# A change to a kernel

A Trainium2 kernel in raw Bass. Each change is traced through the code before it is run; then its result is given, and at the end why.

## The inputs

From the reference program:

~~~python
D_MODEL = 1024
BATCH = 1
SEQ = 256
DEPTH = 2
DEC_BATCH = 8
DEC_SEQ = 1
PAST_LEN = 2048
PAGE_SIZE = 128
RWKV_HEADS = 8
RWKV_HEAD_DIM = 64
RWKV_WIDTH = RWKV_HEADS * RWKV_HEAD_DIM
DECAY_LORA = 64
ICLR_LORA = 64
GATE_LORA = 128
GN_EPS = 64e-5
MLA_HEADS = 8
QK_NOPE_DIM = 64
QK_ROPE_DIM = 32
V_HEAD_DIM = 64
MLA_WIDTH = MLA_HEADS * V_HEAD_DIM
Q_LORA = 256
KV_LORA = 128
ROPE_THETA = 10000.0
MLA_SCALE = (QK_NOPE_DIM + QK_ROPE_DIM) ** -0.5
Q_BLOCK = 128
RWKV_PROJ = 3 * RWKV_WIDTH + DECAY_LORA + ICLR_LORA + GATE_LORA
MLA_PROJ = Q_LORA + KV_LORA + QK_ROPE_DIM
IN_PROJ = RWKV_PROJ + MLA_PROJ
MIX_WIDTH = RWKV_WIDTH + MLA_WIDTH
N_MEM = 256
MEM_HEADS = 4
MEM_HEAD_DIM = D_MODEL // MEM_HEADS
D_FF = 2816
RMS_EPS = 1e-6
kernel_name = 'hymba_rwkv7_mla_macaron_step'
~~~

The reference program's inputs, by name, type and shape:

~~~text
x_prompt: float32 [1, 256, 1024]
x_sample: float32 [8, 1, 1024]
cache_ckv: float32 [2, 160, 128, 128]
cache_krope: float32 [2, 160, 128, 32]
state_wkv: float32 [2, 8, 8, 64, 64]
state_shift: float32 [2, 8, 1792]
cache_mem_k: float32 [2, 8, 256, 4, 256]
cache_mem_v: float32 [2, 8, 256, 4, 256]
page_table: int32 [8, 16]
mem_prompt: float32 [1, 256, 1024]
norm_ffn1: float32 [2, 1024]
ffn1_w_gate: float32 [2, 1024, 2816]
ffn1_w_up: float32 [2, 1024, 2816]
ffn1_w_down: float32 [2, 2816, 1024]
norm_mix: float32 [2, 1024]
w_in: float32 [2, 1024, 2208]
shift_mu: float32 [2, 1792]
rwkv_w0: float32 [2, 512]
rwkv_w_up: float32 [2, 64, 512]
rwkv_a0: float32 [2, 512]
rwkv_a_up: float32 [2, 64, 512]
rwkv_g_up: float32 [2, 128, 512]
rwkv_k_k: float32 [2, 512]
rwkv_k_a: float32 [2, 512]
rwkv_r_k: float32 [2, 8, 64]
rwkv_gn_w: float32 [2, 512]
rwkv_gn_b: float32 [2, 512]
mla_q_norm: float32 [2, 256]
mla_w_uq: float32 [2, 256, 768]
mla_kv_norm: float32 [2, 128]
mla_w_uk: float32 [2, 128, 8, 64]
mla_w_uv: float32 [2, 128, 8, 64]
w_out: float32 [2, 1024, 1024]
norm_cross: float32 [2, 1024]
norm_mem: float32 [2, 1024]
mem_w_q: float32 [2, 1024, 1024]
mem_w_k: float32 [2, 1024, 1024]
mem_w_v: float32 [2, 1024, 1024]
mem_w_o: float32 [2, 1024, 1024]
norm_ffn2: float32 [2, 1024]
ffn2_w_gate: float32 [2, 1024, 2816]
ffn2_w_up: float32 [2, 1024, 2816]
ffn2_w_down: float32 [2, 2816, 1024]
norm_final: float32 [1024]
~~~

## The kernel

This version passes the check below. Parts that the changes do not touch are left out, as marked.

~~~python
from contextlib import ExitStack
import numpy as np
import concourse.bass as bass
from concourse import mybir
ALU = mybir.AluOpType
ACT = mybir.ActivationFunctionType
AX = mybir.AxisListType
F32 = mybir.dt.float32
I32 = mybir.dt.int32
P = 128
DEPTH, D, SEQ, NS = 2, 1024, 256, 8
NT = SEQ + NS
KD = D // P
FF = 2816
KF = FF // P
H, HD = 8, 64
NJ = H // 2
RW = 14
NOPE, ROPE, CL = 64, 32, 128
QT = 2
# ... lines 21 to 26 left out
MH, MD, NM = 4, 256, 256
MLA_SCALE = (NOPE + ROPE) ** -0.5
MEM_SCALE = MD ** -0.5
RMS_EPS, GN_EPS = 1e-6, 64e-5
DECAY_C = float(np.exp(-0.5))
NEG = -1e30
VEC = {}
for _name, _tiles in (("ffn1", 8), ("mix", 8), ("cross", 8), ("ffn2", 8), ("mem", 8), ("mu", 14), ("w0", 4),
# ... lines 35 to 37 left out
NV = sum(t for _, t in VEC.values())
# ... lines 39 to 44 left out
SW = {}
for _name, _cols in (("uq_nope", QT * NJ * P), ("uq_rope", QT * 2 * P), ("uk", NJ * CL), ("uv", H * HD),
# ... lines 47 to 53 stand in the diff
    def __init__(self, name, sem, total, where, unit):
        self.name, self.sem, self.unit, self.where = name, sem, unit, where
        self.base, self.per = total
        self.count = {"before": 0, "layer": 0, "after": 0}
    def by(self, instruction, times=1):
        instruction.then_inc(self.sem, self.unit)
        self.count[self.where["phase"]] += times
# ... lines 61 to 63 left out
    def at(self, k):
        phase = self.where["phase"]
        if phase == "before":
            return self.sem, self.unit * k
        if phase == "after":
            return self.sem, self.unit * (self.base + DEPTH * self.per + k)
        return self.sem, self.where["layer"] * (self.unit * self.per) + (k + self.base) * self.unit
# ... lines 71 to 73 left out
    def by(self, instruction):
        self.shared.by(instruction)
        self.place = self.shared.count["layer"]
    def at(self, k):
        return self.shared.at(self.place)
MILESTONES = {
    "tensor_milestones": "ckv_turned qs_ready snew_ready sv_turned so_turned gn_mean bonus_ready gn_var "
                         "gate_up",
    "vector_milestones": "cq_ready ckv_ready kr_ready qs_out kk_raw logw_ready sv_ready state_ready so_ready so_out "
                         "z_cleared rkr_ready centred bonus_out rwkv_mixed memg_ready ms_less_max "
# ... lines 84 to 86 left out
MILESTONE_OF = {name: shared for shared, names in MILESTONES.items() for name in names.split()}
class Chain:
    def __init__(self, engine, done):
        self.engine, self.done = engine, done
    def __call__(self, instruction, signal=None):
        signal = signal or self.done
# ... lines 93 to 95 left out
class Region:
    def __init__(self, tensor, start, end):
        self.tensor, self.at, self.end = tensor, start, end
    def take(self, *dims, parts=P):
        n = int(np.prod(dims))
# ... lines 101 to 108 left out
def build(nc, t, totals):
# ... lines 110 to 112 left out
    def signal(name):
        if name in MILESTONE_OF:
            if name not in milestones:
                milestones[name] = Milestone(signal(MILESTONE_OF[name]), totals.get(name, 1))
            return milestones[name]
        if name not in signals:
            unit = 16 if "loaded" in name or "spread" in name or name == "stored" else 1
            signals[name] = Signal(name, ctx.enter_context(nc.semaphore(name)), totals.get(name, (0, 0)), where, unit)
        return signals[name]
    def sbuf(name, shape, dtype=F32):
        return ctx.enter_context(nc.sbuf_tensor(name, shape, dtype))
    with ctx:
        ctx.enter_context(nc.allow_non_contiguous_dma("small strided pieces"))
        bank = [ctx.enter_context(nc.psum_tensor(f"bank{i}", [P, 512], F32)) for i in range(8)]
        con = sbuf("con", [P, NC_])
        vectors = sbuf("vectors", [P, DEPTH * NV + KD])
        vec = sbuf("vec", [P, NV])
        ones = sbuf("ones", [P, P])
        xT = sbuf("xT", [P, KD, NT])
        hT = sbuf("hT", [P, KD, NT])
        sq = sbuf("sq", [P, KD, NT])
        rstd = sbuf("rstd", [P, NT])
        ring_a = sbuf("ring_a", [P, 2, 2, KD, P])
        ring_b = sbuf("ring_b", [P, 2, KF, P])
# ... lines 137 to 142 stand in the diff
        arena = sbuf("arena", [P, ARENA])
        vec_dram = nc.dram_tensor("sample_vectors", (6, NS, H * HD), F32, kind="Internal").ap()
# ... lines 145 to 149 left out
        def v(name, k=0):
            at, _ = VEC[name]
            return vec[:, at + k:at + k + 1]
        def sw(name, **dims):
            at, n = SW[name]
# ... lines 155 to 160 stand in the diff
        r = Region(arena, 0, ARENA)
        p = r.take(RW, NT)
# ... lines 163 to 227 left out
        S = r.take(32, HD)
# ... lines 229 to 243 left out
        mixT = hT
        r = Region(arena, 0, ARENA)
        memg = r.take(KD, NM)
        KT = r.take(KD, NM)
        V = r.take(2, D)
# ... lines 249 to 252 left out
        mem_k = r.take(2, KD * NM)
        mem_v = r.take(2, 2 * D)
        m_rows = r.take(NS, NM)
# ... lines 256 to 258 left out
        def mm(out, lhsT, rhs, start=True, stop=True):
            return nc.tensor.matmul(out, lhsT, rhs, start=start, stop=stop)
# ... lines 261 to 263 left out
        def wait_apart(engine, *waits):
            for s, value in waits:
                engine.wait_ge(s, value)
            if engine.engine in kept:
                engine.reg_alu(kept[engine.engine], kept[engine.engine], 16 * 3, ALU.bitwise_and)
# ... lines 269 to 275 left out
        def _(sp):
# ... lines 277 to 279 left out
            loaded.by(sp.dma_start(vectors[:], t["vectors"]))
            loaded.by(sp.dma_start(xT[:], t["x"]))
            def ffn(f, layer):
# ... lines 283 to 288 left out
                with sp.Fori(0, KD // 2) as i:
                    for u in range(2):
                        sp.wait_ge(*signal(f"down_used{u}").at(f * (KD // 2) + i))
# ... lines 292 to 299 stand in the diff
                for n in range(C_BLOCKS):
                    sp.wait_ge(*(used(n - C_SLOTS) if n >= C_SLOTS else signal("cross_ready").at(0)))
                    signal(f"block_loaded{n % C_SLOTS}").by(
                        sp.dma_start(ring_c[:, n % C_SLOTS], t["blocks"][layer, n]))
            where["phase"] = "layer"
            with sp.Fori(0, DEPTH) as layer:
                where["layer"] = layer
                ffn(0, layer)
                blocks(layer)
                ffn(1, layer)
        @block.gpsimd
        def _(pool):
            chain = Chain(pool, signal("pool_step"))
            stored = signal("stored")
# ... lines 314 to 324 left out
            with pool.Fori(0, DEPTH) as layer:
                where["layer"] = layer
                wait_apart(pool, signal("mix_added").at(0),
                           signal("cross_added").at(0))
# ... lines 329 to 335 left out
                stored.by(pool.dma_start(t["o_ckv"][layer], ckv))
                stored.by(pool.dma_start(t["o_krope"][layer], kr[0:ROPE, :]))
                wait_apart(pool, signal("shifted").at(RW))
                stored.by(pool.dma_start(t["o_shift"][layer], shift_out))
# ... lines 340 to 343 left out
                for b in range(3, NS):
# ... lines 345 to 352 left out
                    for n in range(6):
                        src = vec_dram[n].rearrange("b (h k) -> (b h) k", h=H)
                        src = src.rearrange("p (o k) -> p o k", o=1).broadcast_to([NS * H, 2, HD])
                        signal("svb_loaded").by(pool.dma_start(svb[:, n, :], src))
                    signal("svb_loaded").by(
                        pool.dma_start(svv, vec_dram[5].rearrange("b (g v) -> (b g) v", v=32)))
                wait_apart(pool, stored.at(3))
                wait_apart(pool, signal("state_ready").at(1))
                stored.by(pool.dma_start(t["o_wkv_s"][layer], S.rearrange("p a b -> p (a b)")))
# ... lines 362 to 366 left out
                wait_apart(pool, stored.at(4))
# ... lines 368 to 376 left out
                                c("lvl", LEVELS)[:, n:n + 1, :].broadcast_to([P, 4, P]), ALU.mult)
                            signal("level_ready").by(ins)
# ... lines 379 to 385 stand in the diff
                        wait_apart(pool, signal("mem_k_used").at(b - 1))
                    signal(f"mem_k_loaded{b % 2}").by(
# ... lines 388 to 396 left out
                wait_apart(pool, signal("kt_out").at(KD))
                stored.by(pool.dma_start(t["o_mem_k"][layer], KT))
# ... lines 399 to 401 left out
                stored.by(pool.dma_start(t["o_mem_v"][layer], V))
                for b in range(2, NS):
                    load_values(b)
                wait_apart(pool, stored.at(7))
            use_register(pool)
            where["phase"] = "after"
            wait_apart(pool, signal("final_ready").at(1))
            stored.by(pool.dma_start(t["y"], hT[:]))
# ... lines 410 to 428 stand in the diff
                        for k in range(KD):
                            last = mm(bank[2 + u][:, 0:NT], ring_a[:, u, 1, k, :], hT[:, k, :], k == 0, k == KD - 1)
                        signal(f"gu_used{u}").by(last, KF // 2)
                wait_apart(pe, *(signal(f"hidden_ready{u}").at((f + 1) * (KF // 2)) for u in range(2)))
                with pe.Fori(0, KD // 2) as i:
                    for u in range(2):
                        at = f * (KD // 2) + i
                        pe.wait_ge(*signal(f"down_loaded{u}").at(at + 1))
                        pe.wait_ge(*signal(f"ffn_added{u}").at(at))
                        for k in range(KF):
                            last = mm(bank[4 + u][:, 0:NT], ring_b[:, u, k, :], hidden[:, k, :], k == 0, k == KF - 1)
                        signal(f"down_used{u}").by(last, KD // 2)
# ... lines 441 to 461 stand in the diff
                            last = mm(bank[4][:, 0:NT], ones[:], sq[:, k, :], k == 0, k == QT - 1)
                        signal("mla_sum_ready").by(last)
                        signal("mla_sum_ready").by(mm(bank[5][:, 0:NT], ones[:], sq[:, QT, :]))
# ... lines 465 to 743 left out
            def chunk(T, cc):
# ... lines 745 to 756 left out
                for j in range(NJ):
                    cols = slice(j * P, j * P + P)
                    mm(bank[1][:, cols], tok[o0:o0 + CHUNK, 1, cols], U[o0:o0 + CHUNK, cols], True, False)
                    last = mm(bank[1][:, cols], tok[o0:o0 + CHUNK, 2, cols], tok[o0:o0 + CHUNK, 3, cols], False, True)
                signal("z_ready").by(last)
            def outputs(T):
                for j in range(NJ):
# ... lines 764 to 768 left out
                    for i in range(2):
                        h, m = 2 * j + i, NJ * i + j
                        part = out[HD * i:HD * i + HD, :]
                        nc.tensor.matmul(part, U[:, h * HD:h * HD + HD], MR_b[:, m, P:2 * P], start=False,
                                         stop=False, skip_group_check=True)
                        last = nc.tensor.matmul(part, tok[:, 3, h * HD:h * HD + HD], MR_k[:, m, P:2 * P],
                                                start=False, stop=True, skip_group_check=True)
                signal("rwkv_ready").by(last)
            def mix_out():
                pe.wait_ge(*signal("rwkv_mixed").at(1))
                for n in range(KD):
                    if n >= 4:
# ... lines 781 to 799 stand in the diff
                    wv = w.rearrange("p (k n) -> p k n", k=KD)
                    if n >= 2:
                        pe.wait_ge(*signal("v_out").at(n - 1))
                    for k in range(KD):
                        last = mm(bank[4 + T][:, 0:256], memg[:, k, T * P:T * P + P], wv[:, k, :], k == 0, k == KD - 1)
                    signal("v_ready").by(last)
# ... lines 806 to 809 left out
                    for h in range(MH):
                        out = bank[6 + b // 2 % 2][32 * h:32 * h + 32, (b % 2) * NM:(b % 2) * NM + NM]
# ... lines 812 to 818 left out
                def scores(u):
# ... lines 820 to 822 left out
                    for i in range(2):
                        for dt in range(2):
                            k = 2 * (2 * hp + i) + dt
                            last = mm(bank[4 + u % 2][:, i * NM:i * NM + NM], q[:, k, qt * P:qt * P + P], KT[:, k, :],
# ... lines 827 to 875 left out
                for n in range(KD):
                    if n >= 4:
                        pe.wait_ge(*signal("cross_added").at(n - 3))
                    project(C_O, n, n % 4, o, "cross_ready")
            where["phase"] = "before"
            pe.wait_ge(*signal("inputs_loaded").at(3))
            pe.wait_ge(*signal("ones_ready").at(1))
            keep_register(pe)
            for name in 'gu_used0 gu_used1 down_used0 down_used1 cross_ready'.split():
                signal(name).grant(pe)
# ... lines 886 to 903 stand in the diff
            def run(out, in_, func=ACT.Copy, done=None, **more):
                chain(nc.scalar.activation(out, in_, func, **more), signal(done) if done else None)
            def root(ap):
# ... lines 907 to 915 stand in the diff
                        at = f * (KF // 2) + i
                        act.wait_ge(*signal(f"gate_ready{u}").at(at + 1))
# ... lines 918 to 920 left out
            def mixing():
                dest = [cq[:, 0, :], cq[:, 1, :], ckv, kr_raw]
                for n in range(18):
                    act.wait_ge(*signal("proj_ready").at(n + 1))
# ... lines 925 to 927 left out
                    if n == 3:
                        run(sq[:, 0:QT, :].rearrange("p a b -> p (a b)"), cq.rearrange("p a b -> p (a b)"),
                            ACT.Square, "mla_sq_ready")
                        run(sq[:, QT, :], ckv, ACT.Square, "mla_sq_ready")
                    if n == 5:
                        root(rstd[:])
                        root(rstd[:])
# ... lines 935 to 956 left out
                def prepare_rwkv(s):
# ... lines 958 to 960 left out
                    if s == 1:
                        act.wait_ge(*signal("kk_raw").at(1))
                        run(w2.rearrange("p a b -> p (a b)"), kk.rearrange("p a b -> p (a b)"), ACT.Square,
# ... lines 964 to 1015 left out
            def rwkv():
                act.wait_ge(*signal("sample_out").at(NS))
                act.wait_ge(*signal("stored").at(3))
                for T in range(2):
                    act.wait_ge(*signal("decays").at(T + 1))
                    ts = slice(T * P, T * P + P)
                    run(dex, dex, ACT.Exp)
                    run(din, cum[:, :, ts], ACT.Exp)
                    run(dinv, cum[:, :, ts], ACT.Exp, "decays_ready", scale=-1.0)
# ... lines 1025 to 1047 left out
                run(e2.rearrange("p a b -> p (a b)"), oT_flat, ACT.Square, "gn_squared")
                root(e2.rearrange("p a b -> p (a b)"))
                act.wait_ge(*signal("gate_up").at(1))
                for j in range(NJ):
# ... lines 1052 to 1067 stand in the diff
                    act.wait_ge(*signal("mem_k_used").at(2 * n + 2))
                    run(rows(n), bank[6 + n % 2][:, 0:512], done="ms_rows")
# ... lines 1070 to 1093 left out
                for n in range(4):
                    act.wait_ge(*signal("mo_turned").at(n + 1))
                    for b in range(2):
                        run(o[:, :, SEQ + 2 * n + b].rearrange("p (h t) -> p t h", t=2),
                            bank[2 + n][:, 256 * b:256 * b + 256].rearrange("p (t h x) -> p t h x", t=2, h=MH)[:, :, :, 0],
# ... lines 1099 to 1127 stand in the diff
            def out_of(done):
                return signal(done) if done else None
            def tt(out, a, b, op, done=None):
                chain(nc.vector.tensor_tensor(out, a, b, op), out_of(done))
            def ts(out, a, s1, op0, s2=None, op1=None, done=None):
                if op1 is None:
                    chain(nc.vector.tensor_scalar(out, a, s1, None, op0), out_of(done))
                else:
                    chain(nc.vector.tensor_scalar(out, a, s1, s2, op0, op1), out_of(done))
# ... lines 1137 to 1142 left out
            def total(out, a, done=None):
                chain(nc.vector.tensor_reduce(out, a, AX.X, ALU.add), out_of(done))
            def clear(out, done=None):
                chain(nc.vector.memset(out, 0.0), out_of(done))
            def over(ap, *shape):
                return ap.rearrange("p (o n) -> p o n", o=1).broadcast_to(list(shape))
            def last_dim(ap, *shape):
                return ap.rearrange("p (n o) -> p n o", o=1).broadcast_to(list(shape))
            def flat(ap):
                return ap.rearrange("p a b -> p (a b)")
            def root_of_inverse(ap):
                k = signal("inverse_ready").count[where["phase"]] + 1
                chain(nc.vector.reciprocal(ap, ap), signal("inverse_ready"))
                dve.wait_ge(*signal("root_ready").at(k))
# ... lines 1157 to 1170 stand in the diff
                        dve.wait_ge(*signal(f"silu_ready{u}").at(at + 1))
                        dve.wait_ge(*signal(f"gu_used{u}").at(at + 1))
# ... lines 1173 to 1178 stand in the diff
                        dve.wait_ge(*signal(f"down_used{u}").at(at + 1))
                        signal(f"ffn_added{u}").by(
# ... lines 1181 to 1186 stand in the diff
                for u in range(2):
                    clear(ptmp[:, u, 0:1])
                clear(kr_group.rearrange("p a b -> p (a b)"))
                clear(qr_group.rearrange("p a b c -> p (a b c)"))
                dve.wait_ge(*signal("mla_sum_ready").at(1))
                inverse_rms(rstd[:], bank[4][:, 0:NT], QT * P, RMS_EPS)
                for k in range(QT):
                    stt(cq[:, k, :], cq[:, k, :], v("q_norm", k), rstd[:], ALU.mult, ALU.mult,
                        "cq_ready" if k else None)
                dve.wait_ge(*signal("mla_sum_ready").at(2))
                inverse_rms(rstd[:], bank[5][:, 0:NT], CL, RMS_EPS)
                stt(ckv, ckv, v("kv_norm"), rstd[:], ALU.mult, ALU.mult, "ckv_ready")
# ... lines 1199 to 1201 left out
                tt(kr, kr, diff, ALU.add, "kr_ready")
# ... lines 1203 to 1205 left out
                for n, j in enumerate([12, 13] + list(range(12))):
                    dve.wait_ge(*signal("proj_out").at(5 + n))
                    src = ptmp[:, n % 2, :]
                    tt(diff[:, 0:SEQ], src[:, 0:SEQ], src[:, 1:SEQ + 1], ALU.subtract)
                    tt(diff[:, SEQ:NT], shift0[:, j, :], src[:, SEQ + 1:NT + 1], ALU.subtract)
                    stt(p[:, j, :], diff, v("mu", j), src[:, 1:NT + 1], ALU.mult, ALU.add)
                    copy(shift_out[:, j, :], src[:, SEQ:NT + 1], "shifted")
                dve.wait_ge(*signal("ckv_turned").at(1))
                copy(ckv_tok.rearrange("p a b -> p (a b)"), bank[6][:, 0:256])
                for g in range(2):
# ... lines 1216 to 1218 left out
                    tt(qr[:, g, :], qr[:, g, :], diff, ALU.add, "qr_ready")
# ... lines 1220 to 1342 left out
            def rwkv():
                dve.wait_ge(*signal("omla_out").at(NJ))
                dve.wait_ge(*signal("stored").at(3))
# ... lines 1346 to 1348 left out
                for T in range(2):
                    cols = slice(T * P, T * P + P)
# ... lines 1351 to 1367 left out
                    for g in range(2):
# ... lines 1369 to 1372 left out
                        tt(X[:, hs, :], X[:, hs, :], over(ident, *four), ALU.add)
                        tt(XT[:, hs, :], MR_b[:, hs, 0:P], over(c("lvl")[:, 0:P], *four), ALU.mult)
                        tt(XT[:, hs, :], XT[:, hs, :], over(ident, *four), ALU.add, "x_out")
# ... lines 1376 to 1383 left out
                    for cc in range(2):
# ... lines 1385 to 1388 left out
                        tt(U[o0:o0 + CHUNK, :], bank[0][o0:o0 + CHUNK, 0:512], Y0[o0:o0 + CHUNK, :], ALU.add, "u_out")
                        dve.wait_ge(*signal("z_ready").at(n + 1))
                        tt(Z[:, (n + 1) % 3, :], Z[:, n % 3, :], bank[1][:, 0:512], ALU.add)
# ... lines 1392 to 1394 left out
                for j in range(NJ):
                    ts(e1[:, j, :], e1[:, j, :], v("r_k", j), ALU.mult, done="rkr_ready" if j == NJ - 1 else None)
                dve.wait_ge(*signal("gn_mean").at(1))
                for j in range(NJ):
                    stt(oT[:, j, :], bank[j][:, 0:NT], -1.0 / HD, oT[:, j, :], ALU.mult, ALU.add,
# ... lines 1400 to 1405 left out
                for j in range(NJ):
                    ts(e2[:, j, :], bank[j][:, 0:NT], 1.0 / HD, ALU.mult, GN_EPS, ALU.add)
                root_of_inverse(flat(e2))
                tt(flat(oT), flat(oT), flat(e2), ALU.mult)
                for j in range(NJ):
                    ts(oT[:, j, :], oT[:, j, :], v("gn_w", j), ALU.mult, v("gn_b", j), ALU.add)
# ... lines 1412 to 1424 stand in the diff
                def less_max(u):
                    ps = bank[4 + u % 2][:, 0:512].rearrange("p (h k) -> p h k", h=2)
# ... lines 1427 to 1429 left out
                    tt(pr, ps, last_dim(m_st[:, 6, 0:2], P, 2, NM), ALU.subtract, "m_less_max")
                less_max(0)
                for u in range(4):
# ... lines 1433 to 1438 left out
                    tt(pr, pr, last_dim(m_st[:, 7, 0:2], P, 2, NM), ALU.mult, "m_prob_ready")
                dve.wait_ge(*signal("ms_rows").at(4))
                largest(m_st[:, 0, :], m_rows)
                tt(m_rows, m_rows, last_dim(m_st[:, 0, :], P, NS, NM), ALU.subtract, "ms_less_max")
                dve.wait_ge(*signal("ms_exp_ready").at(1))
# ... lines 1444 to 1452 stand in the diff
            ts(rows_idx[:], rows_idx[:], PER, ALU.mult)
# ... lines 1454 to 1460 stand in the diff
                where["layer"] = layer
                copy(vec[:], vectors[:, bass.ds(layer * NV, NV)])
                norm(1, lambda k: v("ffn1", k), xT, hT, "h_ready")
                ffn(0)
                norm(2, lambda k: v("mix", k), xT, hT, "h_ready")
                mixing()
                ts(rows_idx[:], rows_idx[:], t["cache_ckv"].shape[1] * PER, ALU.add, done="index_ready")
                rwkv()
                cross()
                norm(5, lambda k: v("ffn2", k), xT, hT, "h_ready")
                dve.wait_ge(*signal("stored").at(7))
                ffn(1)
            use_register(dve)
            where["phase"] = "after"
            norm(1, lambda k: vectors[:, DEPTH * NV + k:DEPTH * NV + k + 1], xT, hT, "final_ready")
    return ({name: (s.count["before"], s.count["layer"]) for name, s in signals.items()}
            | {name: m.place for name, m in milestones.items()})
def lay_out_constants():
    con = np.zeros((P, NC_), np.float32)
    def put(name, a):
        at, n = CON[name]
        con[:, at:at + n] = a.reshape(P, n)
    i = np.arange(P)
    row, col = i[:, None], i[None, :]
    put("ident", np.eye(P))
    put("blk", (row // HD == col // HD).astype(np.float32))
    rot = np.where((row == col + 16) & (col % 32 < 16), -1.0, 0.0) + np.where((row == col - 16) & (col % 32 >= 16), 1.0, 0.0)
    put("rot", rot)
    put("sel", np.stack([(row == 32 * g + col % 32) for g in range(4)], 1).astype(np.float32))
    pos = np.concatenate([np.arange(SEQ), np.full(NS, PAST)]).astype(np.float32)
    inv = np.float32(10000.0) ** (-np.arange(16, dtype=np.float32) / np.float32(16))
    ang = pos[None, :] * inv[i % 16][:, None]
    put("cos", np.cos(ang))
    put("sin", np.sin(ang))
    put("causal", np.where(col <= row, 0.0, NEG))
    same = row // CHUNK == col // CHUNK
    strict, incl = same & (row < col), same & (row <= col)
    put("mk", np.stack([strict, incl], 1).astype(np.float32))
    put("mb", np.stack([strict * 1.0, incl * -1.0], 1))
# ... lines 1500 to 1502 left out
    put("lvl", np.stack(lvl, 1))
    put("neg0", level(col, row, 0) * -1.0)
    put("keep", np.broadcast_to(np.arange(SEQ) % CHUNK != 0, (P, SEQ)).astype(np.float32))
    return con
def kernel(**inputs):
    import concourse.bacc as bacc
    from concourse.bass_utils import run_bass_kernel_spmd
    a = {k: np.asarray(v) for k, v in inputs.items()}
    L = DEPTH
    def cols(w, n):
        _, k, m = w.shape
        return w.reshape(L, k // P, P, m // n, n).transpose(0, 3, 2, 1, 4)
    def rows(v):
        return v.reshape(L, -1, P).transpose(0, 2, 1)
    arrays = {"constants": lay_out_constants()}
    for f in ("ffn1", "ffn2"):
        arrays[f"{f}_gu"] = np.stack([cols(a[f"{f}_w_gate"], P), cols(a[f"{f}_w_up"], P)], 3)
        arrays[f"{f}_down"] = cols(a[f"{f}_w_down"], P)
    w_in = a["w_in"]
    q0 = RW * P
    w_in = np.concatenate([w_in[:, :, q0:q0 + QT * P + CL]] + [w_in[:, :, q0 + QT * P + CL:]] * 4
                          + [w_in[:, :, q0 - 2 * P:q0], w_in[:, :, :q0 - 2 * P]], 2)
# ... lines 1525 to 1532 stand in the diff
    arrays["small"] = np.concatenate(
        [x.reshape(L, P, -1) for x in (uq[..., :NOPE], uq[..., NOPE:], uk, a["mla_w_uv"],
                                       np.concatenate([a["rwkv_w_up"], a["rwkv_a_up"]], 1), a["rwkv_g_up"])], 2)
    vec = np.concatenate([rows(v) for v in (
        a["norm_ffn1"], a["norm_mix"], a["norm_cross"], a["norm_ffn2"], a["norm_mem"], a["shift_mu"], a["rwkv_w0"],
        a["rwkv_a0"], a["rwkv_k_k"], a["rwkv_k_a"], a["rwkv_r_k"].reshape(L, -1), a["rwkv_gn_w"], a["rwkv_gn_b"],
        a["mla_q_norm"], a["mla_kv_norm"])], 2)
    arrays["vectors"] = np.concatenate([vec[0], vec[1], a["norm_final"].reshape(KD, P).T], 1)
    x = np.concatenate([a["x_prompt"][0], a["x_sample"][:, 0]], 0)
    arrays["x"] = x.T.reshape(KD, P, NT).transpose(1, 0, 2)
    arrays["mem"] = a["mem_prompt"][0].T.reshape(KD, P, NM).transpose(1, 0, 2)
    arrays["shift0"] = a["state_shift"].reshape(L, NS, RW, P).transpose(0, 3, 2, 1)
    arrays["cache_ckv"] = a["cache_ckv"]
    arrays["cache_krope"] = a["cache_krope"]
    arrays["state_wkv"] = a["state_wkv"]
    arrays["mem_k"] = a["cache_mem_k"].reshape(L, NS, NM, KD, P).transpose(0, 1, 4, 3, 2)
    arrays["mem_v"] = a["cache_mem_v"].reshape(L, NS, 2, P, D).transpose(0, 1, 3, 2, 4)
    arrays["pages"] = np.repeat(a["page_table"].T, PER, axis=0)
    arrays["page_part"] = np.repeat((np.arange(P, dtype=np.int32) % PER)[:, None], NS, axis=1)
    arrays = {k: np.ascontiguousarray(v) for k, v in arrays.items()}
    outs = {"y": (P, KD, NT), "o_ckv": (L, P, NT), "o_krope": (L, ROPE, NT), "o_wkv": (L, P, NJ, P),
            "o_shift": (L, P, RW, NS + 1), "o_mem_k": (L, P, KD, NM), "o_mem_v": (L, P, 2, D),
            "o_wkv_s": (L, P, 32 * HD)}
    totals = {}
    for _ in range(2):
        nc = bacc.Bacc("TRN2", target_bir_lowering=False, num_devices=1)
        t = {k: nc.dram_tensor(f"in_{k}", v.shape, mybir.dt.from_np(v.dtype), kind="ExternalInput").ap()
             for k, v in arrays.items()}
        t.update({k: nc.dram_tensor(f"out_{k}", s, F32, kind="ExternalOutput").ap() for k, s in outs.items()})
        totals = build(nc, t, totals)
    r = run_bass_kernel_spmd(nc, [{f"in_{k}": x for k, x in arrays.items()}], core_ids=[0]).results[0]
    got = {k: r[f"out_{k}"] for k in outs}
    y = got["y"].transpose(2, 1, 0).reshape(NT, D)
    ckv, kr = got["o_ckv"].transpose(0, 2, 1), got["o_krope"].transpose(0, 2, 1)
    wkv = np.stack([got["o_wkv"][:, HD * (h % 2):HD * (h % 2) + HD, h // 2, HD * (h % 2):HD * (h % 2) + HD]
                    for h in range(H)], 1).transpose(0, 1, 3, 2)[:, None]
    shift = got["o_shift"].transpose(0, 3, 2, 1).reshape(L, NS + 1, RW * P)
    mem_k = got["o_mem_k"].transpose(0, 3, 2, 1).reshape(L, 1, NM, MH, MD)
    mem_v = got["o_mem_v"].transpose(0, 2, 1, 3).reshape(L, 1, NM, MH, MD)
    out = (y[None, :SEQ], y[SEQ:, None], ckv[:, None, :SEQ], kr[:, None, :SEQ], wkv, shift[:, None, 0],
           mem_k, mem_v, ckv[:, SEQ:, None], kr[:, SEQ:, None], got["o_wkv_s"].reshape(L, NS, H, HD, HD),
           shift[:, 1:])
    return tuple(np.ascontiguousarray(o) for o in out)
~~~

## The check

Each version is built for the chip and then run in the instruction-level simulator with its race detector on. The run must end, and the outputs must be finite and agree with the reference within bounds. A version can fail by a data race, a semaphore race, a deadlock, NaN or inf, wrong values, a read of memory that it has not written, or a refusal by the build. The simulator fills memory that was never written with NaN and refuses most reads of bytes that still belong to an earlier tile.

## Change 1, to the kernel above

~~~diff
--- before.py
+++ after.py
@@ -47,7 +47,7 @@
                      ("wa_up", H * HD), ("g_up", H * HD)):
     SW[_name] = (sum(t for _, t in SW.values()), _cols)
 NSW = sum(t for _, t in SW.values())
-C_IN, C_OUT, C_MEMK, C_Q, C_MEMV, C_O = 0, 9, 13, 17, 21, 25
+C_IN, C_OUT, C_Q, C_MEMK, C_MEMV, C_O = 0, 9, 13, 17, 21, 25
 C_BLOCKS = 29
 C_SLOTS = 2
 class Signal:
@@ -137,6 +137,7 @@
         ring_c = sbuf("ring_c", [P, C_SLOTS, 2 * D])
         shift0 = sbuf("shift0", [P, RW, NS])
         small = sbuf("small", [P, NSW])
+        spare = sbuf("spare", [P, 1])
         rows_idx = sbuf("rows_idx", [P, NS], I32)
         part_idx = sbuf("part_idx", [P, NS], I32)
         ARENA = 25140
@@ -155,6 +156,7 @@
             ap = small[:, at:at + n]
             return ap.rearrange(f"p ({' '.join(dims)}) -> p {' '.join(dims)}", **dims) if dims else ap
         ident = c("ident")
+        squares, mem_squares = sq[:, 2, :], sq[:, 3, :]
         r = Region(arena, 0, ARENA)
         hidden = r.take(KF, NT)
         silu = r.take(2, NT)
@@ -292,8 +294,8 @@
                         signal(f"down_loaded{u}").by(
                             sp.dma_start(ring_b[:, u], down[layer, 2 * i + u]), KD // 2)
             def used(n):
-                for first, name in ((C_O, "cross_ready"), (C_MEMV, "v_ready"), (C_Q, "mq_ready"),
-                                    (C_MEMK, "kt_ready"), (C_OUT, "mix_ready"), (C_IN, "proj_ready")):
+                for first, name in ((C_O, "cross_ready"), (C_MEMV, "v_ready"), (C_MEMK, "kt_ready"),
+                                    (C_Q, "mq_ready"), (C_OUT, "mix_ready"), (C_IN, "proj_ready")):
                     if n >= first:
                         return signal(name).at(2 * (n - first) + 2)
             def blocks(layer):
@@ -379,7 +381,7 @@
                 wait_apart(pool, signal("z_out").at(4))
                 stored.by(pool.dma_start(t["o_wkv"][layer], Z[:, 1, :].rearrange("p (j v) -> p j v", j=NJ)))
                 wait_apart(pool, stored.at(5))
-                wait_apart(pool, signal("mix_added").at(KD))
+                wait_apart(pool, signal("rwkv_mixed").at(1))
                 signal("mem_loaded").by(pool.dma_start(memg, t["mem"]))
                 def load_keys(b):
                     if b >= 2:
@@ -410,19 +412,18 @@
             wait_apart(pool, stored.at(1))
         @block.tensor
         def _(pe):
-            def sum_squares(n, into=6):
-                pe.wait_ge(*signal("sq_ready").at(n))
-                for k in range(KD):
-                    last = mm(bank[into][:, 0:NT], ones[:], sq[:, k, :], k == 0, k == KD - 1)
-                signal("sumsq_ready").by(last)
+            def sum_squares(into=6, memory=False):
+                signal("sumsq_ready").by(mm(bank[into][:, 0:NT], ones[:], mem_squares if memory else squares))
             def ffn(f):
-                wait_apart(pe, signal("h_ready").at(3 * f + 1))
+                wait_apart(pe, signal("h_ready").at(6 * f + 1))
                 with pe.Fori(0, KF // 2) as i:
                     for u in range(2):
                         at = f * (KF // 2) + i
                         pe.wait_ge(*signal(f"gu_loaded{u}").at(at + 1))
                         pe.wait_ge(*signal(f"silu_ready{u}").at(at))
                         for k in range(KD):
+                            if k == KD // 2:
+                                pe.wait_ge(*signal("h_ready").at(6 * f + 2))
                             last = mm(bank[u][:, 0:NT], ring_a[:, u, 0, k, :], hT[:, k, :], k == 0, k == KD - 1)
                         signal(f"gate_ready{u}").by(last, KF // 2)
                         pe.wait_ge(*signal(f"hidden_ready{u}").at(at))
@@ -441,21 +442,22 @@
             def block_of(n):
                 pe.wait_ge(*signal(f"block_loaded{n % C_SLOTS}").at(n // C_SLOTS + 1))
                 return ring_c[:, n % C_SLOTS, :]
-            def project(first, tile, n, rhs, ready, width=NT):
+            def project(first, tile, n, rhs, ready, width=NT, h=None):
                 blk = first + tile // 2
                 if tile % 2 == 0:
                     block_of(blk)
                 w = ring_c[:, blk % C_SLOTS, :].rearrange("p (u k n) -> p u k n", u=2, k=KD)
                 for k in range(KD):
+                    if h and tile == 0 and k % (KD // 2) == 0:
+                        pe.wait_ge(*signal("h_ready").at(h + 2 * k // KD))
                     last = mm(bank[n][:, 0:width], w[:, tile % 2, k, :], rhs[:, k, 0:width], k == 0, k == KD - 1)
                 signal(ready).by(last)
                 return last
             def mixing():
-                pe.wait_ge(*signal("h_ready").at(2))
                 for n in range(18):
                     if n >= 4:
                         pe.wait_ge(*signal("proj_out").at(n - 3))
-                    project(C_IN, n, n % 4, hT, "proj_ready")
+                    project(C_IN, n, n % 4, hT, "proj_ready", h=3)
                     if n == 5:
                         pe.wait_ge(*signal("mla_sq_ready").at(2))
                         for k in range(QT):
@@ -781,19 +783,21 @@
                         pe.wait_ge(*signal("mix_added").at(n - 3))
                     project(C_OUT, n, n % 4, mixT, "mix_ready")
             def cross():
-                sum_squares(3)
-                sum_squares(4, 5)
-                pe.wait_ge(*signal("memg_ready").at(1))
+                pe.wait_ge(*signal("squares_added").at(KD))
                 pe.wait_ge(*signal("mix_added").at(KD))
+                sum_squares(5)
                 for n in range(KD):
                     if n >= 4:
-                        pe.wait_ge(*signal("kt_out").at(n - 3))
+                        pe.wait_ge(*signal("mq_out").at(n - 3))
+                    if n == 6:
+                        pe.wait_ge(*signal("squares_added").at(2 * KD))
+                        sum_squares(memory=True)
+                    project(C_Q, n, n % 4, hT, "mq_ready", h=5)
+                pe.wait_ge(*signal("memg_ready").at(1))
+                for n in range(KD):
+                    pe.wait_ge(*signal("mq_out" if n < 4 else "kt_out").at(KD if n < 4 else n - 3))
                     project(C_MEMK, n, n % 4, memg, "kt_ready", NM)
-                pe.wait_ge(*signal("h_ready").at(3))
-                for n in range(KD):
-                    pe.wait_ge(*signal("kt_out" if n < 4 else "mq_out").at(KD if n < 4 else n - 3))
-                    project(C_Q, n, n % 4, hT, "mq_ready")
-                pe.wait_ge(*signal("mq_out").at(KD))
+                pe.wait_ge(*signal("kt_out").at(KD))
                 for n in range(8):
                     b, T = n, n % 2
                     w = (block_of(C_MEMV + n // 2) if T == 0 else w)
@@ -886,18 +890,25 @@
             where["phase"] = "layer"
             with pe.Fori(0, DEPTH) as layer:
                 where["layer"] = layer
-                sum_squares(1)
+                for u in range(2):
+                    pe.wait_ge(*signal(f"part_added{u}").at(0))
+                sum_squares()
                 ffn(0)
-                sum_squares(2)
+                for u in range(2):
+                    pe.wait_ge(*signal(f"part_added{u}").at(KD // 2))
+                sum_squares()
                 mixing()
                 rwkv()
                 mix_out()
                 cross()
-                sum_squares(5)
+                pe.wait_ge(*signal("squares_added").at(3 * KD))
+                sum_squares()
                 ffn(1)
             use_register(pe)
             where["phase"] = "after"
-            sum_squares(1)
+            for u in range(2):
+                pe.wait_ge(*signal(f"part_added{u}").at(0))
+            sum_squares()
         @block.scalar
         def _(act):
             chain = Chain(act, signal("act_step"))
@@ -907,9 +918,9 @@
                 k = signal("root_ready").count[where["phase"]] + 1
                 act.wait_ge(*signal("inverse_ready").at(k))
                 run(ap, ap, ACT.Sqrt, "root_ready")
-            def square(src):
-                run(sq[:].rearrange("p a b -> p (a b)"), src.rearrange("p a b -> p (a b)"), ACT.Square, "sq_ready")
-                root(rstd[:])
+            def root_of_norm(width=NT):
+                run(spare[:, 0:1], spare[:, 0:1], ACT.Sqrt)
+                root(rstd[:, 0:width])
             def ffn(f):
                 with act.Fori(0, KF // 2) as i:
                     for u in range(2):
@@ -1052,16 +1063,15 @@
                     run(gate[:, j, :], bank[4 + j][:, 0:NT], done="gate_out" if j == NJ - 1 else None)
             oT_flat = oT.rearrange("p a b -> p (a b)")
             def cross():
-                act.wait_ge(*signal("mem_loaded").at(1))
-                run(sq[:, :, 0:NM], memg, ACT.Square, "sq_ready")
-                root(rstd[:, 0:NM])
-                square(xT[:])
+                root_of_norm()
+                for n in range(KD):
+                    if n == 6:
+                        root(rstd[:, 0:NM])
+                    act.wait_ge(*signal("mq_ready").at(n + 1))
+                    run(q[:, n, :], bank[n % 4][:, 0:NT], done="mq_out")
                 for n in range(KD):
                     act.wait_ge(*signal("kt_ready").at(n + 1))
                     run(KT[:, n, :], bank[n % 4][:, 0:NM], done="kt_out")
-                for n in range(KD):
-                    act.wait_ge(*signal("mq_ready").at(n + 1))
-                    run(q[:, n, :], bank[n % 4][:, 0:NT], done="mq_out")
                 def rows(n):
                     return m_rows[:, 2 * n:2 * n + 2, :].rearrange("p b m -> p (b m)")
                 for n in range(4):
@@ -1099,29 +1109,23 @@
                             done="mo_out" if b else None)
             where["phase"] = "before"
             act.wait_ge(*signal("inputs_loaded").at(3))
+            act.wait_ge(*signal("ones_ready").at(1))
+            run(spare[:], ones[:, 0:1])
             for name in 'silu_ready0 silu_ready1'.split():
                 signal(name).grant(act)
             where["phase"] = "layer"
             with act.Fori(0, DEPTH) as layer:
                 where["layer"] = layer
-                for u in range(2):
-                    act.wait_ge(*signal(f"ffn_added{u}").at(0))
-                square(xT[:])
+                root_of_norm()
                 ffn(0)
-                for u in range(2):
-                    act.wait_ge(*signal(f"ffn_added{u}").at(KD // 2))
-                square(xT[:])
+                root_of_norm()
                 mixing()
                 rwkv()
-                act.wait_ge(*signal("mix_added").at(KD))
                 cross()
-                act.wait_ge(*signal("cross_added").at(KD))
-                square(xT[:])
+                root_of_norm()
                 ffn(1)
             where["phase"] = "after"
-            for u in range(2):
-                act.wait_ge(*signal(f"ffn_added{u}").at(0))
-            square(xT[:])
+            root_of_norm()
         @block.vector
         def _(dve):
             chain = Chain(dve, signal("dve_step"))
@@ -1157,14 +1161,19 @@
             def inverse_rms(out, sums, n, eps):
                 ts(out, sums, 1.0 / n, ALU.mult, eps, ALU.add)
                 root_of_inverse(out)
-            def norm(n, gain, src, dst, done, width=NT, into=6):
+            def norm(n, gain, src, dst, done, width=NT, into=6, halves=True):
                 dve.wait_ge(*signal("sumsq_ready").at(n))
-                inverse_rms(rstd[:, 0:width], bank[into][:, 0:width], D, RMS_EPS)
+                ts(rstd[:, 0:width], bank[into][:, 0:width], 1.0 / D, ALU.mult, RMS_EPS, ALU.add)
+                root_of_inverse(rstd[:, 0:width])
                 for k in range(KD):
                     stt(dst[:, k, 0:width], src[:, k, 0:width], gain(k), rstd[:, 0:width], ALU.mult, ALU.mult,
-                        done if k == KD - 1 else None)
+                        done if k == KD - 1 or k == KD // 2 - 1 and halves else None)
+            def add_square(src, into, part):
+                n = src.shape[-1]
+                tt(sq[:, part, 0:n], src, src, ALU.mult)
+                tt(into[:, 0:n], into[:, 0:n], sq[:, part, 0:n], ALU.add, "squares_added")
             def ffn(f):
-                wait_apart(dve, signal("h_ready").at(3 * f + 1))
+                wait_apart(dve, signal("h_ready").at(6 * f + 2))
                 with dve.Fori(0, KF // 2) as i:
                     for u in range(2):
                         at = f * (KF // 2) + i
@@ -1173,6 +1182,8 @@
                         signal(f"hidden_ready{u}").by(
                             nc.vector.tensor_tensor(hidden[:, 2 * i + u, :], silu[:, u, :], bank[2 + u][:, 0:NT],
                                                     ALU.mult), KF // 2)
+                clear(squares)
+                wait_apart(dve, signal("h_ready").at(6 * f + 2))
                 with dve.Fori(0, KD // 2) as i:
                     for u in range(2):
                         at = f * (KD // 2) + i
@@ -1181,6 +1192,14 @@
                             nc.vector.scalar_tensor_tensor(out=xT[:, 2 * i + u, :], in0=bank[4 + u][:, 0:NT],
                                                            scalar=0.5, in1=xT[:, 2 * i + u, :], op0=ALU.mult,
                                                            op1=ALU.add), KD // 2)
+                        dve.wait_ge(*signal(f"ffn_added{u}").at(at + 1))
+                        signal(f"part_ready{u}").by(
+                            nc.vector.tensor_tensor(sq[:, u, :], xT[:, 2 * i + u, :], xT[:, 2 * i + u, :],
+                                                    ALU.mult), KD // 2)
+                        dve.wait_ge(*signal(f"part_ready{u}").at(at + 1))
+                        signal(f"part_added{u}").by(
+                            nc.vector.tensor_tensor(squares, squares, sq[:, u, :], ALU.add), KD // 2)
+                        dve.wait_ge(*signal(f"part_added{u}").at(at + 1))
                 for u in range(2):
                     dve.wait_ge(*signal(f"ffn_added{u}").at((f + 1) * (KD // 2)))
             def mixing():
@@ -1412,13 +1431,19 @@
                 tt(flat(oT), flat(oT), flat(bonus), ALU.add)
                 dve.wait_ge(*signal("gate_out").at(1))
                 tt(flat(oT), flat(oT), flat(gate), ALU.mult, "rwkv_mixed")
+                clear(squares)
                 for n in range(KD):
                     dve.wait_ge(*signal("mix_ready").at(n + 1))
                     tt(xT[:, n, :], xT[:, n, :], bank[n % 4][:, 0:NT], ALU.add, "mix_added")
+                    add_square(xT[:, n, :], squares, n % 2)
             def cross():
                 dve.wait_ge(*signal("stored").at(5))
-                norm(3, lambda k: v("mem", k), memg, memg, "memg_ready", NM)
-                norm(4, lambda k: v("cross", k), xT, hT, "h_ready", into=5)
+                norm(3, lambda k: v("cross", k), xT, hT, "h_ready", into=5)
+                clear(mem_squares)
+                dve.wait_ge(*signal("mem_loaded").at(1))
+                for k in range(KD):
+                    add_square(memg[:, k, :], mem_squares, k % 2)
+                norm(4, lambda k: v("mem", k), memg, memg, "memg_ready", NM, halves=False)
                 for n in range(8):
                     dve.wait_ge(*signal("v_ready").at(n + 1))
                     copy(V[:, n % 2, (n // 2) * 256:(n // 2) * 256 + 256], bank[4 + n % 2][:, 0:256], "v_out")
@@ -1444,9 +1469,11 @@
                 total(m_st[:, 1, :], m_rows)
                 chain(nc.vector.reciprocal(m_st[:, 1, :], m_st[:, 1, :]))
                 tt(m_rows, m_rows, last_dim(m_st[:, 1, :], P, NS, NM), ALU.mult, "ms_prob_ready")
+                clear(squares)
                 for n in range(KD):
                     dve.wait_ge(*signal("cross_ready").at(n + 1))
                     tt(xT[:, n, :], xT[:, n, :], bank[n % 4][:, 0:NT], ALU.add, "cross_added")
+                    add_square(xT[:, n, :], squares, n % 2)
             where["phase"] = "before"
             chain(nc.vector.memset(ones[:], 1.0), signal("ones_ready"))
             dve.wait_ge(*signal("index_loaded").at(2))
@@ -1454,7 +1481,10 @@
             tt(rows_idx[:], rows_idx[:], part_idx[:], ALU.add, "index_ready")
             dve.wait_ge(*signal("inputs_loaded").at(3))
             keep_register(dve)
-            for name in 'hidden_ready0 hidden_ready1 ffn_added0 ffn_added1 mix_added cross_added'.split():
+            clear(squares)
+            for k in range(KD):
+                add_square(xT[:, k, :], squares, k % 2)
+            for name in 'part_added0 part_added1 hidden_ready0 hidden_ready1 ffn_added0 ffn_added1 mix_added cross_added'.split():
                 signal(name).grant(dve)
             where["phase"] = "layer"
             with dve.Fori(0, DEPTH) as layer:
@@ -1525,8 +1555,8 @@
     def pairs(w):
         t = cols(w, P)
         return t.reshape(L, t.shape[1] // 2, 2, P, KD, P).transpose(0, 1, 3, 2, 4, 5).reshape(L, -1, P, 2 * D)
-    arrays["blocks"] = np.concatenate([pairs(w_in), pairs(a["w_out"]), pairs(a["mem_w_k"]),
-                                       pairs(a["mem_w_q"]), cols(a["mem_w_v"], 2 * P).reshape(L, -1, P, 2 * D),
+    arrays["blocks"] = np.concatenate([pairs(w_in), pairs(a["w_out"]), pairs(a["mem_w_q"]),
+                                       pairs(a["mem_w_k"]), cols(a["mem_w_v"], 2 * P).reshape(L, -1, P, 2 * D),
                                        pairs(a["mem_w_o"])], 1)
     uq = a["mla_w_uq"].reshape(L, QT, P, H, NOPE + ROPE).transpose(0, 2, 1, 3, 4)
     uk = a["mla_w_uk"].transpose(0, 2, 3, 1).reshape(L, NJ, P, CL).transpose(0, 2, 1, 3)
~~~

### Trace

1. The hunks in order:
- `C_Q` and `C_MEMK` swap to 13 and 17; `used` and the host `blocks` array swap with them.
- `spare` [P,1] is added. `squares` = `sq[:,2,:]` and `mem_squares` = `sq[:,3,:]` are named.
- Pool: the `memg` load waits for `rwkv_mixed` instead of `mix_added` 8.
- PE: `sum_squares` becomes one matmul. `ffn` and `project` wait for `h_ready` in halves. `cross` does Q before K, with sums in banks 5 and 6.
- ACT: `square` is removed, and `root_of_norm` does only the roots. The Q copies come before the K copies.
- DVE: `norm` signals at k=3 and k=7 unless `halves=False`. `add_square`, `part_ready`, `part_added`, the clears and the initial sum are new.

2. Weight blocks. Q tiles 0..7 use blocks 13..16 and K tiles use 17..20. The host concatenates w_in (9), w_out (4), q, k, v, o. `used(14)` gives `mq_ready` at 4, and `used(17)` gives `kt_ready` at 2. All three places agree.

3. Is `squares` overwritten too early? ACT writes `sq[:, QT, :]`, the same slice 2, in `mixing` after `proj_ready` 4. PE issues `sum_squares()` before those projections, and the Trainium skill states that matmuls complete in program order. DVE clears it in `rwkv` long after `mla_sum_ready` 2, so PE has read the MLA squares. In `ffn` and `cross` the clear follows a `norm` that waited for `sumsq_ready`. No overlap.

4. The running sum in the down loop. At i=0, u=0, DVE waits for `ffn_added0`, writes `sq[:,0,:]`, waits for `part_ready0`, adds, and waits for `part_added0`. The middle trip i=2, u=1 does tile 5 with value at+1=3. The last trip adds tile 7. Each u gets 4 increments per ffn, 8 per layer. PE waits for `part_added{u}.at(KD // 2)` after ffn 0, and for `.at(0)` at the next layer, which includes the previous 8. For layer 0 the grant follows the eight `add_square` calls in DVE's program. The bodies of `grant` and `Chain` are left out.

5. `squares_added`: 8 before the layers, then 8 in `rwkv`, 8 for memory and 8 for the cross output, so 24 per layer. PE waits at 8, 16 and 24. These match, and only DVE increments.

6. Layer-phase `h_ready`: norm 1 gives 1,2; norm 2 gives 3,4; norm 3 gives 5,6; norm 5 gives 7,8. Memory uses `memg_ready` with `halves=False`. `project` with h=3 waits for 3 at k=0 and 3+8//8=4 at k=4. With h=5 it waits for 5 and 6. `ffn(1)` waits for 7 and 8. Tiles 0..3 of `hT` are complete at the first value, and tiles 4..7 are read only after the second.

7. Can `cross` deadlock on the root for norm 4? ACT stops at n==6 for `root(rstd[:, 0:NM])`, having given `mq_out` 6. PE at n=6 needs `mq_out` 3 and `squares_added` 16, then issues the memory sum. DVE reaches norm 4 after norm 3 and `mem_loaded`; the load waits for `rwkv_mixed` and `stored` 5, neither of which needs PE's Q tiles. The order of inverses on DVE (cross, memory, ffn2) equals the order of ACT's roots.

8. Banks. Bank 5 was read by ACT as gate output; DVE waits for `gate_out` before `rwkv_mixed`, and PE is behind `mix_added` 8. Bank 6 is rewritten only after `memg_ready`. K tiles 0..3 wait for all eight `mq_out`, which empties banks 0..3. PE later waits for `kt_out` 8 before V. These are ordered.

9. The early `memg` load writes arena floats 0..2047. `mix_out` reads `mixT = hT`, outside the arena, plus `ring_c`; DVE's additions use `xT`, `sq` and banks. Parts of the arena layout are left out, so only the printed readers can be cleared. The memory matmul reads 264 columns of `sq[:,3,:]`, while additions fill 256; `clear(mem_squares)` wrote all 264 first. `spare` is filled from `ones` after `ones_ready`.

10. Which other callers of `norm` inherit the half signal? The final one is `norm(1, lambda k: ..., xT, hT, "final_ready")`, with `halves` left at True. It signals `final_ready` at k=3 and again at k=7, two increments in phase "after". Pool's consumer is unchanged: `wait_apart(pool, signal("final_ready").at(1))`, then `pool.dma_start(t["y"], hT[:])`. In "after", `at(1)` is base + DEPTH*per + 1; nothing signals `final_ready` in the earlier phases, so the value is 1.

11. Is there another wait protecting tiles 4..7? The printed Pool code goes from `use_register(pool)` and the phase change straight to that wait and the DMA. The first increment comes from the instruction for k=3, and DVE then still has four writes into `hT[:, 4..7, :]`. Pool may start its DMA read of all eight tiles meanwhile. The second increment is awaited by nobody on Pool. Could `final_ready` be a milestone in the hidden names? A milestone's place comes from `count["layer"]`, which does not fit a signal made only in "after". The printed form is a plain signal.

12. Weighing. The layer counts, the reordered cross block and the running sums hold on the printed lines. The final norm does not: Pool's store of y is ordered only after the first half of `hT`, so the DMA read of tiles 4..7 and DVE's writes of them are unordered on every schedule. Stale values in y could follow, but the race detector should meet the unordered accesses first. The forecast is a data race on `hT` at the end of the kernel.

Verdict before the run: it fails with a data race (chance of passing: 4 in 100).

### Result

The version failed with a data race.

~~~text
RaceCondition: Single-core race (core 0)
READ(hT) without proper synchronization with prior op WRITE(hT) which is DVE instruction #1307, but this READ is only synchronized with DVE instructions through #1306. The current op is SDMA packets on SWDGE queue 0 (qPoolDynamic) engines 0,1,2,3,4,5,6,7,8,9,10,11,12,13,14,15 (#108 on engine 0).
Prior Instruction I-7743 : DVE TensorScalarPtr wait:S[final_ready]>=1 out=[dt.float32@hT_set+1056:[[2112, 128], [1, 264]]] in=[dt.float32@xT_set+1056:[[2112, 128], [1, 264]], dt.float32@vectors_set+174:[[178, 128], [1, 1]], dt.float32@rstd_set:[[264, 128], [1, 264]]] op0=AluOpType.mult reverse0=False op1=AluOpType.mult reverse1=False apply_transpose=False is_tensor_scalar_addr=False is_scalar_tensor_tensor=True is_tensor_tensor_scan=False negate_second_output=False  update:S[dve_step]++1
Current Instruction I-770 :  PL DMACopy out=[dt.float32@out_y_set:[[2112, 128], [1, 2112]]] in=[dt.float32@hT_set:[[2112, 128], [1, 2112]]] queue=qPoolDynamic mode=Copy oob_is_err=True cce_op=AluOpType.bypass single_packet=False ant_dge_precooked=False  update:S[stored]+=16
~~~

## Trying a fix

Steps 10 and 11 found this: #1307 writes `hT` from column 1056 = 4 * 264, tile 4, while the store is ordered only through #1306, tile 3. The store needs one signal after k=7, so `halves=False` belongs on this norm; its only printed consumer takes all tiles.

~~~diff
--- before.py
+++ after.py
@@ -1503,5 +1503,5 @@
             use_register(dve)
             where["phase"] = "after"
-            norm(1, lambda k: vectors[:, DEPTH * NV + k:DEPTH * NV + k + 1], xT, hT, "final_ready")
+            norm(1, lambda k: vectors[:, DEPTH * NV + k:DEPTH * NV + k + 1], xT, hT, "final_ready", halves=False)
     return ({name: (s.count["before"], s.count["layer"]) for name, s in signals.items()}
             | {name: m.place for name, m in milestones.items()})
~~~

With `halves=False`, `final_ready` rises once, at k=7, and Pool's `at(1)` then covers all eight tiles of `hT`. The k=3 instruction falls back to `dve_step`, as in the version that passed; build recounts totals. The `h_ready` norms keep their halves. The race stood almost at the end, so most of the run was already accepted; the remaining risk is wrong values or a semaphore race that the failure hid. Chance of passing: 91 in 100.

The patched version passed the check.

The run confirms that one `final_ready` after k=7 orders the store of y and that no second fault was hidden behind the race; the patched version was not run on a chip. The patch cures the fault and adds no order beyond what the full store needs. It gives up only a half signal that no printed line needed; Pool's `at(1)` was met by it too early. Pool waiting for `at(2)` would have been the other place to mend; that was not tried.

## Why change 1 failed

The rule comes from the code: a wait covers only the writes up to the increment that it counts. Before the change `done` was given only at `k == KD - 1`, so the same wait covered all eight tiles. The Trainium skill's "Trainium Architecture — The Big Picture" calls unsynchronised concurrent access to the same memory a real hazard. A chip could therefore send stale tiles 4 to 7 to y (not run).

The trace in hindsight. Steps 10 and 11 decided it, and both hold. The message bears out the count: DVE's own instruction for tile 4 waits for `S[final_ready]>=1`, so `final_ready` is a plain semaphore and its first increment in the phase "after" brings it to 1, the value that Pool's `at(1)` asks for. Pool's own wait is not printed in the message. Recounted: `used(14)` gives 4, `used(17)` gives 2, `squares_added` is 24 per layer, `h_ready` is 8 per layer, and four writes follow the first increment. Steps 4 and 9 rested partly on left-out lines, the bodies of `grant` and `Chain` and parts of the arena layout. The patched version changed none of what they weighed, and it passed.

To carry over. When a shared helper begins to signal earlier or more often by default, list every caller and check that each consumer's wait value still covers the last write it reads, including calls after the loop whose consumer the change did not touch.
